# A change to a kernel

A Trainium2 kernel in Tile. Each change is traced through the code before it is run; then its result is given, and at the end why.

## The inputs

From the reference program:

~~~python
D_MODEL = 1024
BATCH = 1
SEQ = 256
DEPTH = 2
N_A_LAYERS = DEPTH // 2
N_B_LAYERS = DEPTH - N_A_LAYERS
LRU_WIDTH = D_MODEL
LRU_HEADS = 8
LRU_BLOCK = LRU_WIDTH // LRU_HEADS
CONV_WIDTH = 4
LRU_C = 8.0
ATTN_HEADS = 16
ATTN_HEAD_DIM = 64
ATTN_WIDTH = ATTN_HEADS * ATTN_HEAD_DIM
Q_BLOCK = 128
PEER_HEADS = 8
PEER_NKEYS = 128
PEER_EXPERTS = PEER_NKEYS * PEER_NKEYS
PEER_TOPK = 16
PEER_QDIM = 256
PEER_HALF = PEER_QDIM // 2
PEER_CHUNK = 128
PLE_DIM = 256
EPS = 1e-6
kernel_name = 'yoco_rglru_stickbreak_peer'
_drawn_inputs = setup_inputs
def setup_inputs(seed: int = 0) -> dict:
    key = jax.random.key(seed)
    ks = jax.random.split(key, 28)
    nrm = jax.random.normal
    f32 = jnp.float32
    a8 = jax.random.uniform(ks[9], (N_A_LAYERS, LRU_WIDTH), f32, 0.9, 0.999)
    a0 = a8 ** (1.0 / LRU_C)
    return {
        'x': nrm(ks[0], (BATCH, SEQ, D_MODEL), f32),
        'p': nrm(ks[1], (DEPTH, BATCH, SEQ, PLE_DIM), f32),
        'norm_mix': 1.0 + 0.02 * nrm(ks[2], (DEPTH, D_MODEL), f32),
        'a_w_in': nrm(ks[3], (N_A_LAYERS, D_MODEL, 2 * LRU_WIDTH), f32) * D_MODEL ** -0.5,
        'a_conv_w': nrm(ks[4], (N_A_LAYERS, CONV_WIDTH, LRU_WIDTH), f32) * CONV_WIDTH ** -0.5,
        'a_conv_b': 0.02 * nrm(ks[5], (N_A_LAYERS, LRU_WIDTH), f32),
        'a_w_r': nrm(ks[6], (N_A_LAYERS, LRU_HEADS, LRU_BLOCK, LRU_BLOCK), f32) * LRU_BLOCK ** -0.5,
        'a_w_i': nrm(ks[7], (N_A_LAYERS, LRU_HEADS, LRU_BLOCK, LRU_BLOCK), f32) * LRU_BLOCK ** -0.5,
        'a_b_r': 0.02 * nrm(ks[8], (N_A_LAYERS, LRU_WIDTH), f32),
        'a_b_i': 0.02 * nrm(ks[10], (N_A_LAYERS, LRU_WIDTH), f32),
        'a_lambda': jnp.log(a0) - jnp.log1p(-a0),
        'a_w_out': nrm(ks[11], (N_A_LAYERS, LRU_WIDTH, D_MODEL), f32) * LRU_WIDTH ** -0.5,
        'kv_norm': 1.0 + 0.02 * nrm(ks[12], (D_MODEL,), f32),
        'w_kv': nrm(ks[13], (D_MODEL, 2 * ATTN_WIDTH), f32) * D_MODEL ** -0.5,
        'b_w_q': nrm(ks[14], (N_B_LAYERS, D_MODEL, ATTN_WIDTH), f32) * D_MODEL ** -0.5,
        'b_w_o': nrm(ks[15], (N_B_LAYERS, ATTN_WIDTH, D_MODEL), f32) * ATTN_WIDTH ** -0.5,
        'norm_ffn': 1.0 + 0.02 * nrm(ks[16], (DEPTH, D_MODEL), f32),
        'peer_w_q': nrm(ks[17], (DEPTH, D_MODEL, PEER_HEADS * PEER_QDIM), f32) * D_MODEL ** -0.5,
        'peer_sub_keys': nrm(ks[18], (DEPTH, PEER_HEADS, 2, PEER_NKEYS, PEER_HALF), f32) * PEER_HALF ** -0.5,
        'peer_u': nrm(ks[19], (DEPTH, PEER_EXPERTS, D_MODEL), f32) * D_MODEL ** -0.5,
        'peer_v': nrm(ks[20], (DEPTH, PEER_EXPERTS, D_MODEL), f32) * (PEER_HEADS * PEER_TOPK) ** -0.5,
        'norm_ple': 1.0 + 0.02 * nrm(ks[21], (DEPTH, D_MODEL), f32),
        'ple_w_gate': nrm(ks[22], (DEPTH, D_MODEL, D_MODEL), f32) * D_MODEL ** -0.5,
        'ple_w_proj': nrm(ks[23], (DEPTH, PLE_DIM, D_MODEL), f32) * PLE_DIM ** -0.5,
        'final_norm': 1.0 + 0.02 * nrm(ks[24], (D_MODEL,), f32),
    }
def setup_inputs(seed=0):
    import zlib
    import numpy as np
    out = dict(_drawn_inputs(seed))
    spreads = {}
    factors = {'norm_mix': 5.044,
     'a_b_r': 8.0,
     'a_b_i': 8.0,
     'kv_norm': 5.493,
     'norm_ffn': 29.029,
     'norm_ple': 200.0,
     'final_norm': 23.282}
    for name, (base, spread) in spreads.items():
        noise = np.random.default_rng([zlib.crc32(name.encode()), seed]).standard_normal(out[name].shape)
        drawn = base * np.exp(spread * noise) if base else spread * noise
        out[name] = __import__('jax').numpy.asarray(drawn.astype(out[name].dtype))
    for name, factor in factors.items():
        out[name] = (out[name] * factor).astype(out[name].dtype)
    return out
~~~

## The kernel

This version passes the check below. Parts that the changes do not touch are left out, as marked.

~~~python
from contextlib import ExitStack
import concourse.bass as bass
import concourse.tile as tile
from concourse import mybir
from concourse._compat import with_exitstack
from concourse.masks import make_identity
F32 = mybir.dt.float32
F32R = mybir.dt.float32r
BF16 = mybir.dt.bfloat16
I32 = mybir.dt.int32
U32 = mybir.dt.uint32
AF = mybir.ActivationFunctionType
ALU = mybir.AluOpType
AX = mybir.AxisListType
PSUM = bass.MemoryType.PSUM
DRAM = bass.MemoryType.DRAM
P = 128
D = 1024
C = D // P
T = 256
DEPTH = 2
NK = 128
K = 16
HEADS = 8
TS = 128
QT = 4
NQ = (T - TS) // QT
PIECES = 16
EPS = 1e-6
LOWEST = -3.0e38
MASKED = -1.0e30
VECS = ["norm_mix0", "norm_mix1", "conv_w0", "conv_w1", "conv_w2", "conv_w3", "conv_b",
        "b_r", "b_i", "lam", "kv_norm", "norm_ffn0", "norm_ffn1", "norm_ple0", "norm_ple1",
        "final_norm"]
class Columns:
    def __init__(self, tiles):
        self.tiles = tiles
    def __getitem__(self, key):
        n = D // len(self.tiles)
        k = key[1].start // n
        return self.tiles[k][:, key[1].start - k * n:key[1].stop - k * n]
class Trunk:
    def __init__(self, ctx, tc, a):
        self.ctx, self.tc, self.nc, self.a = ctx, tc, tc.nc, a
        nc = self.nc
        self.const = ctx.enter_context(tc.tile_pool(name="const", bufs=1))
        self.hid = ctx.enter_context(tc.tile_pool(name="hid", bufs=1))
        self.raws = ctx.enter_context(tc.tile_pool(name="raws", bufs=3))
        self.halves = ctx.enter_context(tc.tile_pool(name="halves", bufs=3))
        self.small = ctx.enter_context(tc.tile_pool(name="small", bufs=1))
        self.dram = ctx.enter_context(tc.tile_pool(name="dram", bufs=1, space=DRAM))
        self.ps_acc = ctx.enter_context(tc.tile_pool(name="ps_acc", bufs=1, space=PSUM))
        self.ps_lin = ctx.enter_context(tc.tile_pool(name="ps_lin", bufs=2, space=PSUM))
        self.ps_misc = ctx.enter_context(tc.tile_pool(name="ps_misc", bufs=2, space=PSUM))
# ... lines 55 to 57 left out
        self.vec = c.tile([P, len(VECS), C], F32, name="vec")
        self.h = self.row_of(self.hid, "h")
        nc.sync.dma_start(self.vec, a["vecs"])
        self.ready = {}
        self.asked, self.cleared = [0] * DEPTH, [0] * DEPTH
        self.head = ExitStack()
        pool = self.head.enter_context(tc.tile_pool(name="head", bufs=1, side="right", reuse_waits="tile"))
        raw = [pool.tile([P, D // 2], F32, name=f"raw{k}") for k in range(2)]
# ... lines 66 to 74 left out
        self.mean = c.tile([P, 1], F32, name="mean")
        nc.vector.memset(self.mean, 1.0 / D)
        self.eps = c.tile([P, 1], F32, name="eps")
        nc.vector.memset(self.eps, EPS)
        self.least = c.tile([P, 1], F32, name="least")
        nc.vector.memset(self.least, 1.3e-35)
        self.ident = c.tile([P, P], F32, name="ident")
        make_identity(nc, self.ident)
        self.iota = c.tile([P, K], BF16, name="iota")
        nc.gpsimd.iota(self.iota, pattern=[[1, K]], base=0, channel_multiplier=0,
                       allow_small_or_imprecise_dtypes=True)
        self.pos = c.tile([P, 2], F32, name="pos")
        nc.gpsimd.iota(self.pos, pattern=[[P, 2]], base=0, channel_multiplier=1,
                       allow_small_or_imprecise_dtypes=True)
        self.ints = c.tile([P, NK], F32, name="ints")
        nc.gpsimd.iota(self.ints, pattern=[[1, NK]], base=0, channel_multiplier=0,
                       allow_small_or_imprecise_dtypes=True)
        self.zero = c.tile([P, 128], F32, name="zero")
        nc.vector.memset(self.zero, 0.0)
        self.G = [self.dram.tile([NK * NK * TS, 1], F32, name=f"G{l}") for l in range(DEPTH)]
    def row_of(self, pool, name):
        return [pool.tile([P, T], F32, name=f"{name}{i}") for i in range(C)]
    def uid(self, s):
        self.n += 1
        return f"{s}_{self.n}"
    def v(self, name, c):
        return self.vec[:, VECS.index(name), c:c + 1]
    def split(self, raw, hi, lo):
        self.copied = self.nc.scalar.copy(out=hi, in_=raw)
        self.lows.append(self.nc.vector.tensor_tensor(out=lo, in0=raw, in1=hi.bitcast(F32), op=ALU.subtract))
        return hi, lo
    def pair(self, pool, shape, tag, bufs=None):
        return [pool.tile(shape, F32R, tag=tag + k, name=self.uid(tag + k), bufs=bufs) for k in "HL"]
    def temp(self):
        return self.small.tile([P, T], F32, tag="temp", name=self.uid("temp"), bufs=2)
    def load(self, dst, src):
        with self.tc.issue_after(self.fetched.ins):
            self.nc.sync.dma_start(dst, src)
    def ahead(self, name, i, pool=None):
        self.ready[name, i] = self.fetch(name, i, pool)
    def fetch(self, name, i, pool=None):
        if (name, i) in self.ready:
            return self.ready.pop((name, i))
        raw = self.raws.tile([P, D], F32, tag="raw", name=self.uid("raw"))
        self.fetched = self.nc.sync.dma_start(raw, self.a[name][i])
        return self.split(raw, *self.pair(pool or self.halves, [P, D], "w"))
    def mm3(self, out, sH, sL, mH, mL, start, stop):
        mm = self.nc.tensor.matmul
        mm(out, lhsT=sH, rhs=mH, start=start, stop=False, skip_group_check=True)
        mm(out, lhsT=sH, rhs=mL, start=False, stop=False, skip_group_check=True)
        mm(out, lhsT=sL, rhs=mH, start=False, stop=stop, skip_group_check=True)
    def lin(self, name, i, xs, ps=None):
        wH, wL = self.fetch(name, i)
        if ps is None:
            ps = self.ps_lin.tile([P, T], F32, tag="lin", name=self.uid("lin"))
        for c in range(C):
            s = slice(c * P, (c + 1) * P)
            self.mm3(ps, wH[:, s], wL[:, s], xs[c][0], xs[c][1], c == 0, c == C - 1)
        return ps
    def lins(self, name, tiles, xs, ps=None, abreast=None):
        ps = ps or (lambda k: self.ps_lin.tile([P, T], F32, tag="lin", name=self.uid("lin")))
        n = abreast or 2
        first = [(self.fetch(name, i), ps(k)) for k, i in enumerate(tiles[:n])]
        for cs in ([c] for c in range(C)) if abreast else (range(C - 1), (C - 1,)):
            for (wH, wL), out in first:
                for c in cs:
                    s = slice(c * P, (c + 1) * P)
                    self.mm3(out, wH[:, s], wL[:, s], xs[c][0], xs[c][1], c == 0, c == C - 1)
        for _, out in first:
            yield out
        for k, i in enumerate(tiles[n:]):
            yield self.lin(name, i, xs, ps(k + n))
    def gain(self, pool, c, g, tag):
        hi, lo = self.pair(pool, [P, T], f"{tag}{c}")
        self.nc.scalar.activation(hi, self.h[c], AF.Copy, scale=self.v(g, c))
        self.lows.append(self.nc.vector.scalar_tensor_tensor(
            out=lo, in0=self.h[c], scalar=self.v(g, c), in1=hi.bitcast(F32), op0=ALU.mult, op1=ALU.subtract))
        return hi, lo
    def tally(self, pool, c, adder, tables=None):
        nc = self.nc
        if c == 0:
            self.tot = pool.tile([P, T], F32, tag="tot", name=self.uid("tot"))
        sq = pool.tile([P, T], F32, tag="sq", name=self.uid("sq"), bufs=2) if c else self.tot
        if c == C - 1:
            with self.tc.issue_after(tables.ins):
                tables = nc.scalar.preload_act_table_set("sqrt_and_others")
            with self.tc.issue_after(tables.ins):
                nc.scalar.activation(sq, self.h[c], AF.Square)
            adder = nc.vector
        else:
            nc.scalar.activation(sq, self.h[c], AF.Square)
        if c:
            adder.tensor_tensor(out=self.tot, in0=self.tot, in1=sq, op=ALU.add)
        if c < C - 1:
            return
        ps = self.ps_misc.tile([P, 512], F32, tag="misc", name=self.uid("ss"))
        for t in range(2):
            nc.tensor.matmul(ps[:, T + t:T + t + 1], lhsT=self.tot[:, t * P:(t + 1) * P], rhs=self.mean,
                             start=True, stop=True)
        r = self.small.tile([P, 2], F32, tag="r", name=self.uid("r"))
        self.sqrt = nc.scalar.activation(r, ps[:, T:T + 2], AF.Sqrt, bias=self.eps)
        nc.vector.reciprocal(r, r)
        for t in range(2):
            nc.tensor.matmul(ps[:, t * P:(t + 1) * P], lhsT=r[:, t:t + 1].to_broadcast([P, P]), rhs=self.ident,
                             start=True, stop=True)
        self.rstd = ps[:, :T], r
    def rstd_sb(self, pool):
        ps, r = self.rstd
        row = pool.tile([P, T], F32, tag="row", name=self.uid("row"))
        self.nc.scalar.copy(out=row, in_=ps)
        return row, r
    def add_h(self, c, ps):
        self.nc.vector.tensor_tensor(out=self.h[c], in0=self.h[c], in1=ps, op=ALU.add)
    def clear_some(self, l):
        self.asked[l] += 1
        if self.asked[l] % 3 and self.cleared[l] < PIECES:
            self.clear(l, self.cleared[l])
            self.cleared[l] += 1
    def clear(self, l, k):
        g = self.G[l].rearrange("(p k r f) one -> k p r (f one)", k=PIECES, p=NK, f=128)
        self.load(g[k], self.zero.unsqueeze(1).to_broadcast([P, NK * TS // PIECES // 128, 128]))
    def rglru(self):
        nc, a, tc = self.nc, self.a, self.tc
        V = nc.vector
        with ExitStack() as ph:
            pool = ph.enter_context(tc.tile_pool(name="lru", bufs=1, reuse_waits="tile"))
            gates = [pool.tile([P, 2, 2, P], F32, name=f"gates{i}") for i in range(C // 2)]
            G = nc.gpsimd
            lam = self.vec[:, VECS.index("lam"), :]
            tiny = lambda s: pool.tile([P, C], F32, name=self.uid(s))
            e, d, s, s2, acc, m = (tiny(k) for k in ("e", "d", "s", "s2", "acc", "m"))
# ... lines 206 to 209 left out
            for c in range(C):
                xs.append(self.gain(pool, c, "norm_mix0", "x"))
                self.tally(pool, c, V, last)
            row, _ = self.rstd_sb(pool)
            G.tensor_scalar(out=d, in0=e, scalar1=2.0, scalar2=None, op0=ALU.add)
            V.reciprocal(d, d)
            G.tensor_tensor(out=s, in0=e, in1=d, op=ALU.mult)
            G.tensor_tensor(out=s2, in0=s, in1=s, op=ALU.mult)
            G.tensor_scalar(out=acc, in0=s2, scalar1=1.0 / 21, scalar2=1.0 / 19, op0=ALU.mult, op1=ALU.add)
            for k in range(17, 0, -2):
                G.tensor_tensor(out=acc, in0=acc, in1=s2, op=ALU.mult)
                G.tensor_scalar(out=acc, in0=acc, scalar1=1.0 / k, scalar2=None, op0=ALU.add)
            G.tensor_tensor(out=acc, in0=acc, in1=s, op=ALU.mult)
            sp8, nsp8 = tiny("sp8"), tiny("nsp8")
            G.tensor_scalar(out=m, in0=m, scalar1=8.0, scalar2=None, op0=ALU.mult)
            G.tensor_scalar(out=acc, in0=acc, scalar1=16.0, scalar2=None, op0=ALU.mult)
            G.tensor_tensor(out=sp8, in0=acc, in1=m, op=ALU.add)
            G.tensor_scalar(out=nsp8, in0=sp8, scalar1=-1.0, scalar2=None, op0=ALU.mult)
            xc, rg, ig, av = (self.row_of(pool, k) for k in ("xc", "rg", "ig", "av"))
            spare = lambda k: self.ps_acc.tile([P, T], F32, tag=f"acc{k % 4}", name=self.uid("x"))
            lins = self.lins("w_in", range(C, 2 * C), xs, spare)
            for c in range(C):
                ps = next(lins)
                if c % 2 == 0:
                    if c + 1 < C:
                        self.ahead("w_in", C + c + 1)
                    self.load(gates[c // 2], a["w_gates"][c // 2])
                self.clear_some(0)
                o = xc[c]
                xb = pool.tile([P, T], F32, tag="xb", name=self.uid("xb"), bufs=2)
                V.tensor_tensor(out=xb, in0=ps, in1=row, op=ALU.mult)
                nc.scalar.activation(o, xb, AF.Identity, scale=self.v("conv_w3", c), bias=self.v("conv_b", c))
                for j in range(1, 4):
                    V.scalar_tensor_tensor(out=o[:, j:], in0=xb[:, :T - j], scalar=self.v(f"conv_w{3 - j}", c),
                                           in1=o[:, j:], op0=ALU.mult, op1=ALU.add)
                g = self.ps_misc.tile([P, 2, T], F32, tag="misc", name=self.uid("gate"))
                nc.tensor.matmul(g[:, 0], lhsT=gates[c // 2][:, c % 2, 0], rhs=o, start=True, stop=True)
                nc.tensor.matmul(g[:, 1], lhsT=gates[c // 2][:, c % 2, 1], rhs=o, start=True, stop=True)
                nc.scalar.activation(rg[c], g[:, 0], AF.Sigmoid, bias=self.v("b_r", c))
                last = nc.scalar.activation(ig[c], g[:, 1], AF.Sigmoid, bias=self.v("b_i", c))
            y = []
            for c in range(C):
                ps = self.lin("w_in", c, xs, self.ps_acc.tile([P, T], F32, tag=f"acc{c % 4}", name=self.uid("y")))
                self.clear_some(0)
                y.append(pool.tile([P, T], F32, name=f"y{c}"))
                V.tensor_tensor(out=y[c], in0=ps, in1=row, op=ALU.mult)
                r = rg[c]
                with tc.issue_after(last.ins):
                    nc.scalar.activation(av[c], r, AF.Exp, scale=nsp8[:, c:c + 1])
                    tanh = nc.scalar.activation(r, r, AF.Tanh, scale=sp8[:, c:c + 1])
                sq = pool.tile([P, T], F32, tag="asq", name=self.uid("asq"), bufs=2)
                G.tensor_tensor(out=sq, in0=av[c], in1=av[c], op=ALU.mult)
                V.scalar_tensor_tensor(out=r, in0=sq, scalar=1.0, in1=r, op0=ALU.add, op1=ALU.mult)
                G.tensor_tensor(out=ig[c], in0=ig[c], in1=xc[c], op=ALU.mult)
            for i in range(3):
                self.ahead("w_out", i, None if i else pool)
            for c in range(C):
                with tc.issue_after(tanh.ins):
                    sqrt = nc.scalar.activation(rg[c], rg[c], AF.Sqrt, bias=self.least)
            gs = []
            for c in range(-4, C):
                if c >= 0:
                    with tc.issue_after(sqrt.ins):
                        nc.scalar.activation(y[c], y[c], AF.Gelu_apprx_tanh)
                    V.tensor_tensor(out=y[c], in0=xc[c], in1=y[c], op=ALU.mult)
# ... lines 275 to 290 left out
    def attention(self):
        nc, a, V, tc = self.nc, self.a, self.nc.vector, self.tc
        with ExitStack() as ph:
            pool = ph.enter_context(tc.tile_pool(name="att", bufs=1, reuse_waits="tile"))
            work = ph.enter_context(tc.tile_pool(name="attw", bufs=2, reuse_waits="tile"))
            ntri = pool.tile([P, P], F32, name="ntri")
            nones = pool.tile([P, P], F32, name="nones")
            valid = pool.tile([P, P], F32, name="valid")
            hide = pool.tile([P, P], BF16, name="hide")
            identb = pool.tile([P, P], BF16, name="identb")
# ... lines 301 to 309 left out
            vv = pool.tile([P, 2, D], F32, name="vv")
# ... lines 311 to 316 left out
            spare = lambda k: self.ps_acc.tile([P, T], F32, tag=f"acc{k % 4}", name=self.uid("k"))
# ... lines 318 to 321 left out
            acc = [self.ps_acc.tile([P, 512], F32, tag=f"acc{i}", name=self.uid("acc")) for i in range(4)]
# ... lines 323 to 333 left out
            for g in range(C):
                ps = self.lin("w_qa", g, xq)
                self.clear_some(1)
                qT = work.tile([P, T], F32, tag="qT", name=self.uid("qT"))
                V.scalar_tensor_tensor(out=qT, in0=ps, scalar=0.125, in1=row, op0=ALU.mult, op1=ALU.mult)
                oT = self.temp()
                for j in range(2):
                    hs = slice(j * 64, (j + 1) * 64)
                    z = self.ps_misc.tile([P, 384], F32, tag="misc", name=self.uid("z"))
# ... lines 343 to 345 left out
                    sp = work.tile([P, 384], F32, tag="sp", name=self.uid("sp"))
# ... lines 347 to 357 left out
                    A = work.tile([P, 384], F32, tag="A", name=self.uid("A"))
                    exp = nc.scalar.activation(A, z, AF.Exp)
                    o = self.ps_acc.tile([P, 512], F32, tag=f"acc{j}", name=self.uid("o"))
# ... lines 361 to 375 left out
    def route(self, l, hd, pool, xs, r):
        nc, a, V = self.nc, self.a, self.nc.vector
        tl = lambda shape, dt, s, bufs=None: pool.tile(shape, dt, tag=s, name=self.uid(s), bufs=bufs)
        keys = tl([P, 2, NK], F32, "keys")
        self.load(keys, a[f"keys{l}"][:, 2 * hd:2 * hd + 2])
        ps_s = self.ps_acc.tile([P, 2, 2, NK], F32, tag=f"acc{hd % 4}", name=self.uid("ps_s"))
        if hd == 0:
            pss = list(self.lins(f"w_q{l}", range(2), xs))
        else:
            spare = lambda p: self.ps_acc.tile([P, T], F32, tag=f"acc{2 + p}", name=self.uid("q")) if hd == 1 else None
            pss = [self.lin(f"w_q{l}", 2 * hd + p, xs, spare(p)) for p in range(2)]
        for p in range(2):
            qT = self.small.tile([P, T], F32, tag="qT", name=self.uid("qT"), bufs=2)
            nc.scalar.copy(out=qT, in_=pss[p])
            for t in range(2):
                nc.tensor.matmul(ps_s[:, t, p], lhsT=qT[:, t * P:(t + 1) * P], rhs=keys[:, p],
                                 start=True, stop=True)
        S = ps_s
        sv, si = tl([P, 2, 2, K], F32, "sv"), tl([P, 2, 2, K], U32, "si")
        for t in range(2):
            for p in range(2):
                yield
                s, s2 = S[:, t, p], tl([P, NK], F32, "s2")
                V.max(out=sv[:, t, p, :8], in_=s)
                V.match_replace(out=s2, in_to_replace=sv[:, t, p, :8], in_values=s, imm_value=LOWEST)
                V.max(out=sv[:, t, p, 8:], in_=s2)
                V.max_index(out=si[:, t, p, :8], in_max=sv[:, t, p, :8], in_values=s)
                V.max_index(out=si[:, t, p, 8:], in_max=sv[:, t, p, 8:], in_values=s2)
        yield
        sif = tl([P, 2, 2, K], BF16, "sif")
        V.tensor_copy(out=sif, in_=si)
        cand, cand2 = tl([P, 2, 80], F32, "cand"), tl([P, 80], F32, "cand2")
        V.tensor_tensor(out=cand[:, :, :16], in0=sv[:, :, 1, :], in1=sv[:, :, 0, 0:1].to_broadcast([P, 2, 16]),
                        op=ALU.add)
        V.tensor_tensor(out=cand[:, :, 16:72].rearrange("p t (a b) -> p t a b", b=8),
                        in0=sv[:, :, 0, 1:8].unsqueeze(3).to_broadcast([P, 2, 7, 8]),
                        in1=sv[:, :, 1, 0:8].unsqueeze(2).to_broadcast([P, 2, 7, 8]), op=ALU.add)
        V.tensor_tensor(out=cand[:, :, 72:80], in0=sv[:, :, 0, 8:16],
                        in1=sv[:, :, 1, 0:1].to_broadcast([P, 2, 8]), op=ALU.add)
        cv, ci = tl([P, 2, K], F32, "cv"), tl([P, 2 * K], U32, "ci")
        for t in range(2):
# ... lines 417 to 422 left out
            if t == 0:
                yield
        yield
        gt, gs = tl([P, 2, K], F32, "gt"), tl([P, 2, 1], F32, "gs")
        V.tensor_tensor(out=gt, in0=cv, in1=cv[:, :, 0:1].to_broadcast([P, 2, K]), op=ALU.subtract)
        if r is not None:
            V.tensor_tensor(out=gt, in0=gt, in1=r.unsqueeze(2).to_broadcast([P, 2, K]), op=ALU.mult)
        nc.scalar.activation(gt, gt, AF.Exp)
        row, col = tl([P, 2 * K], U32, "row"), tl([P, 2 * K], U32, "col")
        V.tensor_scalar(out=row, in0=ci, scalar1=3, scalar2=None, op0=ALU.logical_shift_right)
        V.tensor_scalar(out=col, in0=ci, scalar1=7, scalar2=None, op0=ALU.bitwise_and)
        ab, tail, b8 = tl([P, 2 * K, 2], BF16, "ab"), tl([P, 2 * K], F32, "tail"), tl([P, 2 * K], F32, "b8")
        V.scalar_tensor_tensor(out=tail, in0=row, scalar=9.0, in1=col, op0=ALU.is_equal, op1=ALU.mult)
        V.tensor_scalar(out=b8, in0=row, scalar1=1.0, scalar2=8.0, op0=ALU.is_equal, op1=ALU.mult)
        V.tensor_scalar(out=ab[:, :, 0], in0=row, scalar1=-1.0, scalar2=0.0, op0=ALU.add, op1=ALU.max)
        V.tensor_tensor(out=ab[:, :, 0], in0=ab[:, :, 0], in1=tail, op=ALU.add)
        V.tensor_tensor(out=ab[:, :, 1], in0=col, in1=tail, op=ALU.subtract)
        V.tensor_tensor(out=ab[:, :, 1], in0=ab[:, :, 1], in1=b8, op=ALU.add)
        yield
        hot = tl([P, 4 * K, K], BF16, "hot")
        V.tensor_tensor(out=hot, in0=self.iota.unsqueeze(1).to_broadcast([P, 4 * K, K]),
                        in1=ab.rearrange("p k x -> p (k x)").unsqueeze(2).to_broadcast([P, 4 * K, K]),
                        op=ALU.is_equal)
        yield
        h4 = hot.rearrange("p (t k x) a -> p t k (x a)", t=2, x=2)
        V.tensor_tensor(out=h4, in0=h4,
                        in1=sif.rearrange("p t x a -> p t (x a)").unsqueeze(2).to_broadcast([P, 2, K, 2 * K]),
                        op=ALU.mult)
        yield
        ks = slice(hd * K, (hd + 1) * K)
        V.tensor_reduce(out=self.picks[:, :, ks].rearrange("p t k x -> p t (k x)"),
                        in_=hot.rearrange("p (t m) a -> p t m a", t=2), axis=AX.X, op=ALU.add)
        first, second = self.picks[:, 0, ks, 0], self.picks[:, 0, ks, 1]
        ef, ei = tl([P, K], F32, "ef"), self.places[:, ks]
        V.scalar_tensor_tensor(out=ef, in0=second, scalar=float(NK), in1=first, op0=ALU.mult, op1=ALU.add)
        V.tensor_scalar(out=ei, in0=ef, scalar1=float(TS), scalar2=self.pos[:, 0:1], op0=ALU.mult, op1=ALU.add)
        V.tensor_reduce(out=gs, in_=gt, axis=AX.X, op=ALU.add)
        V.reciprocal(gs, gs)
        V.tensor_tensor(out=self.shares[:, :, ks], in0=gt, in1=gs.to_broadcast([P, 2, K]), op=ALU.mult)
        assert self.cleared[l] == PIECES
        mates = []
        for k in range(hd * K, (hd + 1) * K):
            i = nc.gpsimd.indirect_dma_start(
                out=self.G[l][:, :], out_offset=bass.IndirectOffsetOnAxis(ap=self.places[:, k:k + 1], axis=0),
                in_=self.shares[:, 0, k:k + 1], in_offset=None, compute_op=ALU.add)
            for q in mates:
                self.tc.declare_no_dep(i.ins, q.ins, reason="a head's experts are distinct")
            mates.append(i)
        yield
    def turn_picks(self, pool):
        nc, V = self.nc, self.nc.vector
        ps = self.ps_acc.tile([P, 3, T - TS], F32, tag="acc3", name=self.uid("turn"))
        for i, src in enumerate((self.picks[:, 1, :, 0], self.picks[:, 1, :, 1], self.shares[:, 1])):
            nc.tensor.matmul(ps[:, i], lhsT=src, rhs=self.ident, start=True, stop=True)
        which = pool.tile([P, 2, T - TS], F32, name=self.uid("which"))
        gate = pool.tile([P, 2, T - TS], F32R, name=self.uid("gate"))
        nc.scalar.copy(out=which, in_=ps[:, :2])
        nc.scalar.copy(out=gate[:, 0], in_=ps[:, 2])
        V.tensor_tensor(out=gate[:, 1], in0=ps[:, 2], in1=gate[:, 0].bitcast(F32), op=ALU.subtract)
        self.which, self.gate = which, gate.bitcast(F32)
    def hots(self, pool, q):
        V = self.nc.vector
        ts = slice(q * QT, (q + 1) * QT)
        second = pool.tile([P, QT, NK], F32R, tag="second", name=self.uid("second"), bufs=2)
        V.tensor_tensor(out=second, in0=self.ints.unsqueeze(1).to_broadcast([P, QT, NK]),
                        in1=self.which[:, 1, ts].unsqueeze(2).to_broadcast([P, QT, NK]), op=ALU.is_equal)
        first = pool.tile([P, QT, 2, NK], F32R, tag="first", name=self.uid("first"), bufs=2)
        for j in range(QT):
            t = q * QT + j
            for x in range(2):
                V.tensor_scalar(out=first[:, j, x], in0=self.ints, scalar1=self.which[:, 0, t:t + 1],
                                scalar2=self.gate[:, x, t:t + 1], op0=ALU.is_equal, op1=ALU.mult)
        return second, first
    def bank_of_gates(self, q, hots, A, e):
        nc, V = self.nc, self.nc.vector
        second, first = hots
        ps = self.ps_acc.tile([P, QT, NK], F32, tag=f"acc{q % 4}", name=self.uid("gates"))
        for j in range(QT):
            for x in range(2):
                nc.tensor.matmul(ps[:, j], lhsT=second[:, j], rhs=first[:, j, x], start=j == 0 and x == 0,
                                 stop=x == 1, skip_group_check=True)
        ps = ps.rearrange("p j e -> p e j")
        ts = slice(TS + q * QT, TS + (q + 1) * QT)
        V.tensor_tensor(out=A[:, :e, ts], in0=A[:, :e, ts], in1=ps[:, :e], op=ALU.mult)
        nc.scalar.copy(out=A[:, e:, ts], in_=ps[:, e:])
    def before_peer(self):
        self.early_pool, self.first_pool = ExitStack(), ExitStack()
        self.early, self.first = (st.enter_context(self.tc.tile_pool(name=n, bufs=1, side="right", reuse_waits="tile"))
                                  for st, n in ((self.early_pool, "early"), (self.first_pool, "first")))
        self.x0 = []
    def peer(self, l):
        nc, a, V, tc = self.nc, self.a, self.nc.vector, self.tc
        NB, TAIL, NX = 4, 2, 2
        self.side = side = ExitStack()
        with ExitStack() as ph:
            ph.enter_context(self.early_pool)
            early = self.early
            with ExitStack() as up:
                pool = up.enter_context(tc.tile_pool(name="up", bufs=1, reuse_waits="tile"))
                self.picks = pool.tile([P, 2, HEADS * K, 2], F32, name=self.uid("picks"))
                self.shares = pool.tile([P, 2, HEADS * K], F32, name=self.uid("shares"))
                self.places = pool.tile([P, HEADS * K], I32, name=self.uid("places"))
                stage = up.enter_context(ExitStack())
                rt = stage.enter_context(tc.tile_pool(name="route", bufs=1, reuse_waits="tile"))
                with self.first_pool:
                    row, r = self.rstd
                    heads = [self.route(l, hd, rt, self.x0, r) for hd in range(NX)]
                    next(heads[0])
                    xs = []
                    for c in range(C):
                        x = self.temp()
                        V.scalar_tensor_tensor(out=x, in0=self.h[c], scalar=self.v(f"norm_ffn{l}", c),
                                               in1=row, op0=ALU.mult, op1=ALU.mult)
                        xs.append(self.split(x, *self.pair(pool, [P, T], f"x{c}")))
                    for hd in heads[1:]:
                        next(hd)
                acts = ph.enter_context(tc.tile_pool(name="acts", bufs=1, side="right", reuse_waits="tile"))
                A = acts.tile([P, NK, T], F32, name=self.uid("act"))
                while self.cleared[l] < PIECES:
                    self.clear_some(l)
                heads += [self.route(l, hd, rt, xs, None) for hd in range(NX, HEADS)]
                pieces = (hd for hd in heads for _ in hd)
                made, done, begun = [], 0, None
                for e in range(NK):
                    if begun is None and e >= 4:
                        for _ in range(2):
                            with tc.issue_after(self.lows[-1].ins):
                                if next(pieces, None) is None:
                                    begun = begun or e
                        if begun:
                            stage.close()
                            rt = stage.enter_context(tc.tile_pool(name="hots", bufs=1, reuse_waits="tile"))
                            with tc.issue_after(self.lows[-1].ins):
                                self.turn_picks(rt)
                    bank = self.ps_misc.tile([P, T], F32, tag="misc", name=self.uid("u")) if e % 4 > 1 else None
                    ps = self.lin(f"u{l}", e, xs, bank)
                    if begun:
                        with tc.issue_after(self.lows[-1].ins):
                            for hots in made:
                                self.bank_of_gates(NQ - 1 - done, hots, A, e)
                                done += 1
                            until = min(NQ, NQ * (e - begun + 1) // (NK - 3 - begun))
                            made = [self.hots(rt, NQ - 1 - q) for q in range(done, until)]
                    split = T - QT * done
                    if done:
                        g = rt.tile([P, T - TS], F32, tag="gelu", name=self.uid("gelu"), bufs=2)[:, :QT * done]
                        nc.scalar.activation(g, ps[:, split:], AF.Gelu_apprx_tanh)
                    gelu = nc.scalar.activation(A[:, e, :split], ps[:, :split], AF.Gelu_apprx_tanh)
                    if done:
                        V.tensor_tensor(out=A[:, e, split:], in0=g, in1=A[:, e, split:], op=ALU.mult)
                assert done == NQ
            acc = [self.ps_acc.tile([P, 2, T], F32, tag=f"acc{i}", name=self.uid("acc")) for i in range(4)]
            proj_pool = side.enter_context(tc.tile_pool(name="proj", bufs=1, reuse_waits="tile"))
            late = ph.enter_context(tc.tile_pool(name="late", bufs=3, reuse_waits="tile"))
            def gates(e):
                pool = late if e else early
                gt = pool.tile([P, NB, TS], F32, tag="gt", name=self.uid("gt"))
                self.load(gt, self.G[l].rearrange("(p e t) one -> p e (t one)", p=NK, t=TS)[:, e:e + NB])
                return gt
            ahead, tail = gates(0), []
            for e in range(NK):
                if e % NB == 0:
                    gt, ahead = ahead, gates(e + NB) if e + NB < NK else None
                gp = early if e < 2 else late
                with tc.issue_after(self.lows[-3].ins):
                    V.tensor_tensor(out=A[:, e, :TS], in0=A[:, e, :TS], in1=gt[:, e % NB], op=ALU.mult)
                wH, wL = self.split(A[:, e], *self.pair(gp, [P, T], "a", 2 if e < 2 else None))
                tail.append((e, self.fetch(f"v{l}", e), (wH, wL)))
                if NK - TAIL <= e < NK - 1:
                    continue
                for b in range(4):
                    for k, (vH, vL), (wH, wL) in tail:
                        for c in (2 * b, 2 * b + 1):
                            s = slice(c * P, (c + 1) * P)
                            self.mm3(acc[b][:, c % 2], vH[:, s], vL[:, s], wH, wL,
                                     k == 0 and c % 2 == 0, k == NK - 1)
                tail = []
        self.nextx = side.enter_context(tc.tile_pool(name="nextx", bufs=1, reuse_waits="tile"))
        self.xk, self.ys = [], []
        with ExitStack() as ph:
            pool = ph.enter_context(tc.tile_pool(name="ple", bufs=1, reuse_waits="tile"))
# ... lines 604 to 607 left out
            for c in range(C):
                self.add_h(c, acc[c // 2][:, c % 2])
                xs.append(self.gain(pool, c, f"norm_ple{l}", "x"))
                self.tally(pool, c, nc.gpsimd, gelu)
            row, _ = self.rstd_sb(pool)
            spare = lambda k: self.ps_acc.tile([P, T], F32, tag=f"acc{k % 4}", name=self.uid("gate"))
            lins = self.lins(f"w_gate{l}", range(C), xs, spare)
            gated = []
            helper = lambda c: V if c >= (C - 3 if l == DEPTH - 1 else C - 1) else nc.gpsimd
            for c in range(C + 1):
                if c < C:
                    g = pool.tile([P, T], F32, tag="gate", name=self.uid("gate"), bufs=3)
                    V.tensor_tensor(out=g, in0=next(lins), in1=row, op=ALU.mult)
                    sig = nc.scalar.activation(g, g, AF.Sigmoid)
                    gated.append(g)
                if c:
                    self.add_h(c - 1, gated[c - 1])
# ... lines 625 to 632 left out
    def after_ple(self, l, c):
        if l == 0:
            self.xk.append(self.gain(self.nextx, c, "kv_norm", "xk"))
        else:
            y = self.nextx.tile([P, T], F32, name=f"y{c}")
            self.nc.vector.tensor_scalar(out=y, in0=self.h[c], scalar1=self.v("final_norm", c), scalar2=None,
                                         op0=ALU.mult)
            self.ys.append(y)
    def proj(self, l, pool):
        nc = self.nc
        raw = self.raws.tile([P, D], F32, tag="raw", name=self.uid("praw"))[:, :2 * T]
# ... lines 644 to 647 left out
        for c in range(C):
            ps = self.ps_lin.tile([P, T], F32, tag="lin", name=self.uid("proj"))
# ... lines 650 to 654 left out
    def finish(self):
        r, _ = self.rstd
        with self.tc.tile_pool(name="fin", bufs=1, reuse_waits="tile") as pool:
            for c in range(0, C, 2):
                y = pool.tile([P, 2, T], F32, name=f"y{c}")
                for k in range(2):
                    self.nc.vector.tensor_tensor(out=y[:, k], in0=self.ys[c + k], in1=r, op=ALU.mult)
                self.nc.sync.dma_start(self.a["out"][:, c:c + 2], y)
        self.side.close()
    def run(self):
        self.rglru()
        self.peer(0)
        self.attention()
        self.peer(1)
        self.finish()
@with_exitstack
def trunk(ctx, tc, a):
    Trunk(ctx, tc, a).run()
# ... lines 673 to 675 left out
    def chunks(v):
        return v.reshape(C, P).T
    def tiles(w):
        k, n = w.shape
        t = w.reshape(k // P, P, n // P, P).transpose(2, 1, 0, 3)
        return np.ascontiguousarray(t).reshape(n // P, P, k)
# ... lines 682 to 705 left out
def kernel(**inputs):
# ... lines 707 to 711 left out
    a = {k: nc.dram_tensor(k, v.shape, mybir.dt.from_np(v.dtype), kind="ExternalInput").ap()
         for k, v in arrays.items()}
    a["out"] = nc.dram_tensor("out", (P, C, T), F32, kind="ExternalOutput").ap()
# ... lines 715 to 720 left out
~~~

## The check

Each version is built for the chip and then run in the instruction-level simulator with its race detector on. The run must end, and the outputs must be finite and agree with the reference within bounds. A version can fail by a data race, a semaphore race, a deadlock, NaN or inf, wrong values, a read of memory that it has not written, or a refusal by the build. The simulator fills memory that was never written with NaN and refuses most reads of bytes that still belong to an earlier tile. Tile gives a tile its slot at its first write; tiles of one tag take their slots in the order in which the code first writes them, while other ready work may be reordered; a deadlock over slots is found when the kernel is built. The race detector takes semaphore waits and drains, with what follows from them, as order. Queue order serves between TensorE's matmuls and transposes, except in the row-tile case below; on another engine it does not order a compute instruction's write after an earlier compute instruction's read, whatever the distance. It also counts as data races, when nothing orders them, two engines on one PSUM bank and 32-partition quadrant, reads included; two matmuls from different row tiles of one tiling mode into one bank and quadrant; and two Pool instructions in which different Q7 cores both read or both write the same 16 partitions, the cores being counted from each operand's start partition. A wait on an engine's compute instruction covers its earlier compute instructions. Most reads of SBUF or PSUM bytes last written under another tensor's name are refused, padding included.

## Change 1, to the kernel above

~~~diff
--- before.py
+++ after.py
@@ -22,7 +22,10 @@
 NK = 128
 K = 16
 HEADS = 8
-TS = 128
+NG, NJ = 6, 8
+X = NG * NJ
+TS = P + X
+LATE = 3
 QT = 4
 NQ = (T - TS) // QT
 PIECES = 16
@@ -83,8 +86,11 @@
         self.iota = c.tile([P, K], BF16, name="iota")
         nc.gpsimd.iota(self.iota, pattern=[[1, K]], base=0, channel_multiplier=0,
                        allow_small_or_imprecise_dtypes=True)
-        self.pos = c.tile([P, 2], F32, name="pos")
-        nc.gpsimd.iota(self.pos, pattern=[[P, 2]], base=0, channel_multiplier=1,
+        self.pos = c.tile([P, 1], F32, name="pos")
+        nc.gpsimd.iota(self.pos, pattern=[[P, 1]], base=0, channel_multiplier=1,
+                       allow_small_or_imprecise_dtypes=True)
+        self.more = c.tile([P, X], F32, name="more")
+        nc.gpsimd.iota(self.more, pattern=[[1, X]], base=P, channel_multiplier=0,
                        allow_small_or_imprecise_dtypes=True)
         self.ints = c.tile([P, NK], F32, name="ints")
         nc.gpsimd.iota(self.ints, pattern=[[1, NK]], base=0, channel_multiplier=0,
@@ -92,6 +98,8 @@
         self.zero = c.tile([P, 128], F32, name="zero")
         nc.vector.memset(self.zero, 0.0)
         self.G = [self.dram.tile([NK * NK * TS, 1], F32, name=f"G{l}") for l in range(DEPTH)]
+        self.turned = [[self.dram.tile([P, X], dt, name=f"turned{k}{l}") for k, dt in enumerate((I32, F32))]
+                       for l in range(DEPTH)]
     def row_of(self, pool, name):
         return [pool.tile([P, T], F32, name=f"{name}{i}") for i in range(C)]
     def uid(self, s):
@@ -193,6 +201,7 @@
     def clear(self, l, k):
         g = self.G[l].rearrange("(p k r f) one -> k p r (f one)", k=PIECES, p=NK, f=128)
         self.load(g[k], self.zero.unsqueeze(1).to_broadcast([P, NK * TS // PIECES // 128, 128]))
+        assert NK * TS % (PIECES * 128) == 0
     def rglru(self):
         nc, a, tc = self.nc, self.a, self.tc
         V = nc.vector
@@ -455,40 +464,69 @@
         first, second = self.picks[:, 0, ks, 0], self.picks[:, 0, ks, 1]
         ef, ei = tl([P, K], F32, "ef"), self.places[:, ks]
         V.scalar_tensor_tensor(out=ef, in0=second, scalar=float(NK), in1=first, op0=ALU.mult, op1=ALU.add)
-        V.tensor_scalar(out=ei, in0=ef, scalar1=float(TS), scalar2=self.pos[:, 0:1], op0=ALU.mult, op1=ALU.add)
+        V.tensor_scalar(out=ei, in0=ef, scalar1=float(TS), scalar2=self.pos, op0=ALU.mult, op1=ALU.add)
         V.tensor_reduce(out=gs, in_=gt, axis=AX.X, op=ALU.add)
         V.reciprocal(gs, gs)
         V.tensor_tensor(out=self.shares[:, :, ks], in0=gt, in1=gs.to_broadcast([P, 2, K]), op=ALU.mult)
+        if hd < HEADS - LATE:
+            self.scatter(l, hd)
+        yield
+    def scatter(self, l, hd):
         assert self.cleared[l] == PIECES
         mates = []
         for k in range(hd * K, (hd + 1) * K):
-            i = nc.gpsimd.indirect_dma_start(
+            i = self.nc.gpsimd.indirect_dma_start(
                 out=self.G[l][:, :], out_offset=bass.IndirectOffsetOnAxis(ap=self.places[:, k:k + 1], axis=0),
                 in_=self.shares[:, 0, k:k + 1], in_offset=None, compute_op=ALU.add)
             for q in mates:
                 self.tc.declare_no_dep(i.ins, q.ins, reason="a head's experts are distinct")
+            for q, _ in self.mores:
+                self.tc.declare_no_dep(i.ins, q.ins, reason="other positions")
             mates.append(i)
-        yield
+        self.firsts += mates
+    def scatter_more(self, l, hd):
+        for g in range(NG):
+            i = self.nc.gpsimd.indirect_dma_start(
+                out=self.G[l][:, :], out_offset=bass.IndirectOffsetOnAxis(ap=self.place2[:, hd, g:g + 1], axis=0),
+                in_=self.gate2[:, hd, g:g + 1], in_offset=None, compute_op=ALU.add)
+            for q in self.firsts:
+                self.tc.declare_no_dep(i.ins, q.ins, reason="other positions")
+            for q, round in self.mores:
+                if round != g:
+                    self.tc.declare_no_dep(i.ins, q.ins, reason="other positions")
+            self.mores.append((i, g))
+    def turn_more(self, l, pool, turned):
+        V = self.nc.vector
+        place = pool.tile([P, X], I32, name=self.uid("tplace"))
+        ef, gate = self.which[:, 1, :X], self.gate[:, 0, :X]
+        V.scalar_tensor_tensor(out=ef, in0=self.which[:, 1, :X], scalar=float(NK), in1=self.which[:, 0, :X],
+                               op0=ALU.mult, op1=ALU.add)
+        V.scalar_tensor_tensor(out=place, in0=ef, scalar=float(TS), in1=self.more, op0=ALU.mult, op1=ALU.add)
+        V.tensor_copy(out=gate, in_=turned[:, 2, :X])
+        for src, via, dst in ((place, self.turned[l][0], self.place2), (gate, self.turned[l][1], self.gate2)):
+            self.load(via[:, :], src)
+            self.load(dst, via.rearrange("(h k) (j g) -> (k j) h g", h=HEADS, g=NG))
     def turn_picks(self, pool):
         nc, V = self.nc, self.nc.vector
-        ps = self.ps_acc.tile([P, 3, T - TS], F32, tag="acc3", name=self.uid("turn"))
+        ps = self.ps_acc.tile([P, 3, P], F32, tag="acc3", name=self.uid("turn"))
         for i, src in enumerate((self.picks[:, 1, :, 0], self.picks[:, 1, :, 1], self.shares[:, 1])):
             nc.tensor.matmul(ps[:, i], lhsT=src, rhs=self.ident, start=True, stop=True)
-        which = pool.tile([P, 2, T - TS], F32, name=self.uid("which"))
-        gate = pool.tile([P, 2, T - TS], F32R, name=self.uid("gate"))
+        which = pool.tile([P, 2, P], F32, name=self.uid("which"))
+        gate = pool.tile([P, 2, P], F32R, name=self.uid("gate"))
         nc.scalar.copy(out=which, in_=ps[:, :2])
-        nc.scalar.copy(out=gate[:, 0], in_=ps[:, 2])
-        V.tensor_tensor(out=gate[:, 1], in0=ps[:, 2], in1=gate[:, 0].bitcast(F32), op=ALU.subtract)
+        nc.scalar.copy(out=gate[:, 0, X:], in_=ps[:, 2, X:])
+        V.tensor_tensor(out=gate[:, 1, X:], in0=ps[:, 2, X:], in1=gate[:, 0, X:].bitcast(F32), op=ALU.subtract)
         self.which, self.gate = which, gate.bitcast(F32)
+        return ps
     def hots(self, pool, q):
         V = self.nc.vector
-        ts = slice(q * QT, (q + 1) * QT)
+        ts = slice(X + q * QT, X + (q + 1) * QT)
         second = pool.tile([P, QT, NK], F32R, tag="second", name=self.uid("second"), bufs=2)
         V.tensor_tensor(out=second, in0=self.ints.unsqueeze(1).to_broadcast([P, QT, NK]),
                         in1=self.which[:, 1, ts].unsqueeze(2).to_broadcast([P, QT, NK]), op=ALU.is_equal)
         first = pool.tile([P, QT, 2, NK], F32R, tag="first", name=self.uid("first"), bufs=2)
         for j in range(QT):
-            t = q * QT + j
+            t = X + q * QT + j
             for x in range(2):
                 V.tensor_scalar(out=first[:, j, x], in0=self.ints, scalar1=self.which[:, 0, t:t + 1],
                                 scalar2=self.gate[:, x, t:t + 1], op0=ALU.is_equal, op1=ALU.mult)
@@ -522,6 +560,9 @@
                 self.picks = pool.tile([P, 2, HEADS * K, 2], F32, name=self.uid("picks"))
                 self.shares = pool.tile([P, 2, HEADS * K], F32, name=self.uid("shares"))
                 self.places = pool.tile([P, HEADS * K], I32, name=self.uid("places"))
+                self.place2 = pool.tile([P, HEADS, NG], I32, name=self.uid("place2"))
+                self.gate2 = pool.tile([P, HEADS, NG], F32, name=self.uid("gate2"))
+                self.firsts, self.mores = [], []
                 stage = up.enter_context(ExitStack())
                 rt = stage.enter_context(tc.tile_pool(name="route", bufs=1, reuse_waits="tile"))
                 with self.first_pool:
@@ -553,7 +594,12 @@
                             stage.close()
                             rt = stage.enter_context(tc.tile_pool(name="hots", bufs=1, reuse_waits="tile"))
                             with tc.issue_after(self.lows[-1].ins):
-                                self.turn_picks(rt)
+                                self.turn_more(l, rt, self.turn_picks(rt))
+                            late = list(range(HEADS - LATE, HEADS))
+                            for hd in range(HEADS):
+                                if late:
+                                    self.scatter(l, late.pop(0))
+                                self.scatter_more(l, hd)
                     bank = self.ps_misc.tile([P, T], F32, tag="misc", name=self.uid("u")) if e % 4 > 1 else None
                     ps = self.lin(f"u{l}", e, xs, bank)
                     if begun:
~~~

### Trace

1. The hunks in order.
- Constants: `NG, NJ = 6, 8`, `X` = 48, `TS` = 176, `LATE` = 3, so `NQ` = (256 − 176) // 4 = 20.
- `__init__`: `pos` becomes [128, 1]; new `more` [128, 48] holds 128 + column; new DRAM tiles `turned` [128, 48], one I32 and one F32 per layer; `G` grows to 128·128·176 rows.
- `clear`: an assert is added.
- `route`: `scalar2=self.pos`; the scatter moves into `scatter`, called at once for heads 0 to 4.
- New `scatter_more`: six accumulating indirect DMAs per head, from `gate2` at `place2`.
- New `turn_more`: VectorE writes into `which[:, 1, :X]`, `tplace` and `gate[:, 0, :X]`; four DMAs through `turned`.
- `turn_picks`: widths P; the `gate` pair is written from column 48 on; it returns `ps` (tag `acc3`).
- `hots`: columns shifted by X.
- `peer`: tiles `place2`, `gate2`; the calls to `turn_more`, `scatter` (heads 5 to 7) and `scatter_more`.
- `__init__`, `peer` and `route` are partly left out; those lines are not judged.

2. Sizes. 128·176 = 22528 = 11·2048, so the assert holds and `clear` broadcasts 11 runs of 128 per partition; 16·128·11·128 = 2,883,584 = `NK*NK*TS`. The largest place is 16383·176 + 175 = 2,883,583, in bounds and below 2^24, so exact in fp32. `ps` [128, 3, 128] fp32 is 1536 bytes, the size it had with T − TS = 128. SBUF growth: `more` 192 bytes, `tplace` 192, `place2` and `gate2` 192 each, and `gt` from 2048 to 2816 bytes in four slots, about 3.8 KiB in all. The total cannot be formed from the printed lines, so space stays an unknown.

3. Do the three routes cover all tokens? `scatter` covers tokens 0 to 127 through `pos`. Column c of `which` is token 128 + c; `more` gives position 128 + c for c < 48, tokens 128 to 175. `hots` for q reads columns 48 + 4q onward, tokens 176 + 4q, and `bank_of_gates` writes `slice(TS + q * QT, ...)`: q = 0 gives 176..179, q = 19 gives 252..255. `split = T - QT * done` ends at 176. `until` reaches `NQ` at e = begun + (125 − begun) − 1 = 124, so `done == NQ` at e = 125. The cover is exact.

4. Engines and PSUM in `turn_more`. `V.tensor_copy(out=gate, in_=turned[:, 2, :X])` reads the `acc3` bank that ScalarE also reads in `nc.scalar.copy(out=which, in_=ps[:, :2])`. Both accesses are on one tile, and Tile serializes same-bank pairs of two engines within a tensor. `ef` overwrites `which[:, 1, :X]` in place, element for element, while `hots` reads only columns from 48. `gate[:, 0, :X]` is written by the copy before the DMA reads it; `gate[:, 1, :X]` is never written and never read. The copy writes an fp32 view of a tile declared F32R whose other columns feed only VectorE; no matmul reads `gate`. The DMAs keep their dtype on both sides (I32 to I32, F32 view to F32), which the sync queue needs.

5. Are the `declare_no_dep` claims true, given the intended layout? Partition (k, j) of `place2[:, h, g]` is meant to hold slot k of head h for column 6j + g. Inside one DMA, 16 distinct experts times 8 distinct tokens give 128 distinct rows of `G`. Different g means different column modulo 6, so different tokens; equal g across heads keeps its dependency through `if round != g`. `firsts` touch positions below 128 and `mores` positions from 128. `scatter` of different heads keeps its edges, since `mates` is per head. The clears stay ordered before every scatter, as no declaration names them. The claims hold for the values; whether the race detector checks actual indices is not stated, though the index sets are disjoint as traced.

6. Can the view `via.rearrange("(h k) (j g) -> (k j) h g", h=HEADS, g=NG)` be formed? `via` is [128, 48], row stride 48 elements. Splitting gives h = 8 with step 16·48 = 768, k = 16 with step 48, j = 8 with step 6, g = 6 with step 1. An access pattern holds one [step, count] pair per dimension, so the group (k j) needs step(k) = count(j)·step(j). That is 8·6 = 48, which equals step(k). The group is a single dimension [6, 128]: p = 0 at offset 0, p = 9 (k = 1, j = 1) at 54, p = 127 at 762; with h = 7, g = 5 the last offset is 762 + 5376 + 5 = 6143, the last element of 6144. The view is expressible and matches step 5. Its innermost run is 6 elements, 24 bytes, 1024 descriptors over 16 engines, far below the 65,535 limit.

7. DRAM round trip. `self.load(via[:, :], src)` writes all of `turned`, and `self.load(dst, ...)` reads it on the same queue. The Trainium skill, "DMA: Bandwidth & Descriptors", states that one queue does not order two DMAs and that the completion semaphore is needed; Tile tracks this read after write on the DRAM tile and supplies that wait. Each layer has its own pair, fully written before the read. The same page warns that accumulating DMAs on the same bytes lose additions unless ordered; step 5 shows the only pairs that can share bytes keep their edges.

8. Can ordering edges form a cycle? The loads sit inside `issue_after(self.lows[-1].ins)` (VectorE only) and `issue_after(self.fetched.ins)` (sync), both earlier instructions. `turn_more` needs `ps`, whose `acc3` slot is freed after the copy in step 4; the next `acc3` user is `bank_of_gates` at q = 19 (19 % 4 = 3), written later in code. The scatters wait on the loads, the loads on VectorE work that needs no later Pool instruction. `place2` and `gate2` live in `up`, released after the scatters read them. `gates(0)` reads `G` after all scatters and comes after the e loop in code. No cycle appears.

9. Operands. `scalar_tensor_tensor` writing the I32 `place` from fp32 inputs, all starting at partition 0, converts whole numbers below 2^24. `scalar2=self.pos` is a [128, 1] fp32 pointer scalar. `place2[:, hd, g:g + 1]` is [128, 1] I32, one offset per partition, 4-byte aligned. The local name `late` is rebound to the pool later, after the list is spent, and `gates` reads the pool.

10. Values. `gate2` carries the fp32 share from the transposing matmul; `A[:, e, :TS]` times `gt[:, e % NB]` reads `G` as (p e t) with p = second, e = first, equal to (second·128 + first)·176 + position in both `ei` and `place`.

11. Weighing. No fault follows from the printed lines. The open risks are SBUF space (about 3.8 KiB more) and builder checks on the F32R view or the short-run DMA, neither decidable here. The riskiest new access is the accumulate of `scatter_more` on `G`, closed by `if round != g`, which leaves same-token DMAs ordered. The forecast is a pass.

Verdict before the run: it passes the check (chance of passing: 62 in 100).

### Result

The version failed with a data race.

~~~text
RaceCondition: Single-core race (core 0)
READ(G0_141) without proper synchronization with prior op WRITE(G0_141) that updates DMASW0_49 to 288, but this READ only waited on DMASW0_49 >= 272. Both are SDMA packets (numbered per (queue, engine) ring, over the whole run, in the order their producers registered them): prior is packet #136 on SWDGE queue 0 (qPoolDynamic) engine 5; current is packet #142 on SWDGE queue 0 (qPoolDynamic) engine 11: different SDMA engines of one queue, and nothing but a waited semaphore orders packets across engines. Remedy: wait the earlier DMA's semaphore before issuing the later one, or keep every packet o [cut]
Prior Instruction I-4466 :  PL DMACopy wait:S[DMASW0_49]>=272 out=[dt.float32@G0_141_set:[[1, 2883584], [1, 1]]] in=[dt.float32@gate2_212_1372_set+8:[[48, 128], [1, 1]], dt.int32@place2_211_1371_set+8:[[48, 128], [1, 1]], R[Pool_last_index_4464]] queue=qPoolDynamic mode=Copy oob_is_err=True cce_op=AluOpType.add single_packet=False ant_dge_precooked=False  update:S[DMASW0_49]+=16
Current Instruction I-4532 :  PL DMACopy wait:S[DMASW6_49]>=272 out=[dt.float32@G0_141_set:[[1, 2883584], [1, 1]]] in=[dt.float32@gate2_212_1372_set+14:[[48, 128], [1, 1]], dt.int32@place2_211_1371_set+14:[[48, 128], [1, 1]], R[Pool_last_index_4530]] queue=qPoolDynamic mode=Copy oob_is_err=True cce_op=AluOpType.add single_packet=False ant_dge_precooked=False  update:S[DMASW6_49]+=16
~~~

## Trying a fix

The stride 48 is `HEADS*NG`; offset +8 in I-4466 is head 1, g = 2, and +14 in I-4532 is head 2, g = 2. Both add at the same tokens, and two heads may choose one expert. I-4466 raises DMASW0_49 to 288; I-4532 waits only on its own lane, DMASW6_49 >= 272. The message is cut in its remedy. `if round != g` spares this pair a declaration, yet no edge protects it: the writes recorded between them are all declared independent, and the order likely died with them. Heads 5 to 7 in `scatter` share that interleaving. A repair can give every group an order after the whole preceding group. The proven pattern is declarations only inside one head's consecutive DMAs, so both cross-group sets go.

~~~diff
--- before.py
+++ after.py
@@ -481,19 +481,14 @@
             for q in mates:
                 self.tc.declare_no_dep(i.ins, q.ins, reason="a head's experts are distinct")
-            for q, _ in self.mores:
-                self.tc.declare_no_dep(i.ins, q.ins, reason="other positions")
             mates.append(i)
-        self.firsts += mates
     def scatter_more(self, l, hd):
+        mates = []
         for g in range(NG):
             i = self.nc.gpsimd.indirect_dma_start(
                 out=self.G[l][:, :], out_offset=bass.IndirectOffsetOnAxis(ap=self.place2[:, hd, g:g + 1], axis=0),
                 in_=self.gate2[:, hd, g:g + 1], in_offset=None, compute_op=ALU.add)
-            for q in self.firsts:
+            for q in mates:
                 self.tc.declare_no_dep(i.ins, q.ins, reason="other positions")
-            for q, round in self.mores:
-                if round != g:
-                    self.tc.declare_no_dep(i.ins, q.ins, reason="other positions")
-            self.mores.append((i, g))
+            mates.append(i)
     def turn_more(self, l, pool, turned):
         V = self.nc.vector
@@ -563,5 +558,4 @@
                 self.place2 = pool.tile([P, HEADS, NG], I32, name=self.uid("place2"))
                 self.gate2 = pool.tile([P, HEADS, NG], F32, name=self.uid("gate2"))
-                self.firsts, self.mores = [], []
                 stage = up.enter_context(ExitStack())
                 rt = stage.enter_context(tc.tile_pool(name="route", bufs=1, reuse_waits="tile"))
~~~

Each head's six DMAs touch distinct columns modulo 6, so the remaining declarations are true. Every group of six or sixteen now follows its predecessor as the groups of `scatter` did in the passing version, so heads 1 and 2 at g = 2 gain a wait. No tile or byte is added, and the loads need no later scatter, so no cycle arises. The risks are a fault in the DRAM round trip or the `A` values that the race hid. Chance of passing: 82 in 100.

The patched version failed with a data race.

~~~text
RaceCondition: Single-core race (core 0)
READ(G0_141) without proper synchronization with prior op WRITE(G0_141) that updates DMASW3_49 to 224, but this READ only waited on DMASW3_49 >= 208. Both are SDMA packets (numbered per (queue, engine) ring, over the whole run, in the order their producers registered them): prior is packet #107 on SWDGE queue 0 (qPoolDynamic) engine 13; current is packet #114 on SWDGE queue 0 (qPoolDynamic) engine 13: same ring (engine 13), but no packet from #107 up to (not including) #114 carries DMB, and a bit on the later packet itself orders nothing before it. Remedy: DMB on the earlier packet (or one bet [cut]
[cut]
~~~

### A second try, on top of the first

The run shows that the first patch fell short. DMASW3_49 at 224 is that lane's fourteenth DMA, number 13·8 + 3 = 107 from 0, as packet #107; #114 is seven later. A wait on the previous DMA of a lane reaches only eight back. Within one head's DMAs no row repeats, so these belong to different groups; the message is cut before naming them. Likely only a group's first DMA holds edges to the preceding group, while its mates, freed by `declare_no_dep`, rely on queue order. In `scatter` after `scatter_more`, that first one waits for the turned loads and the freed mates may pass it. Repair: from head 5 on, and in `scatter_more`, declare nothing, so each accumulate waits for its predecessor. Heads 0 to 4 keep the proven form.

~~~diff
--- before.py
+++ after.py
@@ -479,16 +479,12 @@
                 out=self.G[l][:, :], out_offset=bass.IndirectOffsetOnAxis(ap=self.places[:, k:k + 1], axis=0),
                 in_=self.shares[:, 0, k:k + 1], in_offset=None, compute_op=ALU.add)
-            for q in mates:
+            for q in mates if hd < HEADS - LATE else []:
                 self.tc.declare_no_dep(i.ins, q.ins, reason="a head's experts are distinct")
             mates.append(i)
     def scatter_more(self, l, hd):
-        mates = []
         for g in range(NG):
-            i = self.nc.gpsimd.indirect_dma_start(
+            self.nc.gpsimd.indirect_dma_start(
                 out=self.G[l][:, :], out_offset=bass.IndirectOffsetOnAxis(ap=self.place2[:, hd, g:g + 1], axis=0),
                 in_=self.gate2[:, hd, g:g + 1], in_offset=None, compute_op=ALU.add)
-            for q in mates:
-                self.tc.declare_no_dep(i.ins, q.ins, reason="other positions")
-            mates.append(i)
     def turn_more(self, l, pool, turned):
         V = self.nc.vector
~~~

The 48 late scatters and 48 turned ones per layer become one chain: each writes `G` under a dependency on its predecessor, so neither reordering nor lane distance can leave two unordered. Its head, the first DMA of head 5, waits for head 4 as before. No bytes are added, and no load needs a later scatter, so no cycle forms. What remains is the early heads' grouping, unchanged from the passing kernel, and a later fault still hidden by the race. Chance of passing: 84 in 100.

The patched version passed the check.

The pass shows no race left in the simulator; the patched version was not run on a chip. It confirms neither the guess about a group's first DMA nor either hunk alone. The first forecast's "Every group of six or sixteen now follows its predecessor" was false. The patch cures the fault with more order than needed: disjoint DMAs within a head, and late scatters beside turned ones, lose their overlap. Heads 0 to 4 still declare their mates independent and could take explicit edges.

## Why change 1 failed

A withheld `declare_no_dep` creates no edge, and a DMA freed from its direct predecessor does not inherit that one's order. The Trainium skill, "DMA: Bandwidth & Descriptors", makes the completion semaphore the order between DMAs. By that page an addition is lost when another write lands inside an accumulate, so a chip can give wrong sums too. Before the change heads followed one another with routing between them, which likely kept their order.

The trace in hindsight. Step 5 went wrong at "equal g across heads keeps its dependency through `if round != g`". It assumed that an edge exists between any two writers of `G` unless declared away. Running the loop in `peer` by hand would have shown that the previous head's same-g DMA is never the latest writer: at least five others lie between in code order, and from head 1 to head 2 there are 21, all named in `declare_no_dep` through `firsts` or `mores`. The order rested on unshown builder behaviour and should have stayed open.

Step 7 ("the only pairs that can share bytes keep their edges") and step 11 ("closed by `if round != g`") inherit the error, although step 11 picked the right access. "`scatter` of different heads keeps its edges" was equally unchecked. The second run still raced with declarations left only inside a head, so an edge between heads cannot be inferred from `mates` being per head. Step 5's reason for the clears, "as no declaration names them", is unsound in the same way, though no run shows a race there. The counts in steps 2, 3 and 6 recount correctly, except that step 2's SBUF sum leaves out the `gelu` tile, which shrinks by 192 bytes in each of two slots.

To carry over. When a change interleaves accumulating DMAs on one DRAM tile and removes edges with `declare_no_dep`, list the writers between each pair that can share rows. If any of them is declared independent of the later DMA, look for an explicit Sync edge or an unbroken chain of undeclared writers, since an omitted declaration does not show that a wait exists.
